# A change to a kernel

A Trainium2 kernel in raw Bass. Each change is traced through the code before it is run; then its result is given, and at the end why.

## The inputs

From the reference program:

~~~python
D_MODEL = 1024
BATCH = 1
SEQ = 512
DEPTH = 1
HEAD_DIM = 64
DSA_HEADS = 8
DSA_Q_RANK = 256
DSA_KV_RANK = 128
IDX_HEADS = 4
IDX_DIM = 64
DSA_TOPK_MAX = 256
MOBA_HEADS = 8
MOBA_BLOCK = 256
MOBA_TOPK = 3
D_FF = 2816
N_MOD = 9
DSA_Q_CHUNK = 128
MOBA_Q_CHUNK = 16
EPS = 1e-6
DSA_WIDTH = DSA_HEADS * HEAD_DIM
MOBA_WIDTH = MOBA_HEADS * HEAD_DIM
IN_SPLITS = (DSA_Q_RANK, DSA_KV_RANK, IDX_DIM, IDX_HEADS, MOBA_WIDTH, MOBA_WIDTH, MOBA_WIDTH, D_MODEL, D_MODEL)
IN_WIDTH = DSA_Q_RANK + DSA_KV_RANK + IDX_DIM + IDX_HEADS + 3 * MOBA_WIDTH + 2 * D_MODEL
kernel_name = "hybrid_dsa_moba_macaron_adaln"
_drawn_inputs = setup_inputs
def setup_inputs(seed: int = 0) -> dict:
    key = jax.random.key(seed)
    ks = jax.random.split(key, 32)
    def nrm(k, shape, scale):
        return jax.random.normal(k, shape, jnp.float32) * scale
    def gain(k, shape):
        return 1.0 + 0.02 * jax.random.normal(k, shape, jnp.float32)
    L = DEPTH
    return {
        "x": nrm(ks[0], (BATCH, SEQ, D_MODEL), 1.0),
        "c": nrm(ks[1], (BATCH, D_MODEL), 1.0),
        "w_ada": nrm(ks[2], (L, D_MODEL, N_MOD * D_MODEL), 0.1 * D_MODEL ** -0.5),
        "b_ada": nrm(ks[3], (L, N_MOD * D_MODEL), 0.01),
        "g_ffn1": gain(ks[4], (L, D_MODEL)),
        "w1_ffn1": nrm(ks[5], (L, D_MODEL, D_FF), D_MODEL ** -0.5),
        "w3_ffn1": nrm(ks[6], (L, D_MODEL, D_FF), D_MODEL ** -0.5),
        "w2_ffn1": nrm(ks[7], (L, D_FF, D_MODEL), D_FF ** -0.5),
        "g_mix": gain(ks[8], (L, D_MODEL)),
        "w_in": nrm(ks[9], (L, D_MODEL, IN_WIDTH), D_MODEL ** -0.5),
        "g_cq": gain(ks[10], (L, DSA_Q_RANK)),
        "g_ckv": gain(ks[11], (L, DSA_KV_RANK)),
        "g_kidx": gain(ks[12], (L, IDX_DIM)),
        "b_kidx": nrm(ks[13], (L, IDX_DIM), 0.01),
        "w_uq": nrm(ks[14], (L, DSA_Q_RANK, DSA_HEADS, HEAD_DIM), DSA_Q_RANK ** -0.5),
        "w_qidx": nrm(ks[15], (L, DSA_Q_RANK, IDX_HEADS, IDX_DIM), DSA_Q_RANK ** -0.5),
        "w_uk": nrm(ks[16], (L, DSA_KV_RANK, DSA_HEADS, HEAD_DIM), DSA_KV_RANK ** -0.5),
        "w_uv": nrm(ks[17], (L, DSA_KV_RANK, DSA_HEADS, HEAD_DIM), DSA_KV_RANK ** -0.5),
        "w_proj_dsa": nrm(ks[18], (L, DSA_WIDTH, D_MODEL), DSA_WIDTH ** -0.5),
        "w_proj_moba": nrm(ks[19], (L, MOBA_WIDTH, D_MODEL), MOBA_WIDTH ** -0.5),
        "w_out": nrm(ks[20], (L, D_MODEL, D_MODEL), D_MODEL ** -0.5),
        "g_ffn2": gain(ks[21], (L, D_MODEL)),
        "w1_ffn2": nrm(ks[22], (L, D_MODEL, D_FF), D_MODEL ** -0.5),
        "w3_ffn2": nrm(ks[23], (L, D_MODEL, D_FF), D_MODEL ** -0.5),
        "w2_ffn2": nrm(ks[24], (L, D_FF, D_MODEL), D_FF ** -0.5),
        "g_final": gain(ks[25], (D_MODEL,)),
    }
def setup_inputs(seed=0):
    import zlib
    import numpy as np
    out = dict(_drawn_inputs(seed))
    spreads = {}
    factors = {'g_ffn1': 2.668, 'g_ckv': 8.0, 'b_kidx': 2.989, 'g_ffn2': 7.078, 'g_final': 2.799}
    for name, (base, spread) in spreads.items():
        noise = np.random.default_rng([zlib.crc32(name.encode()), seed]).standard_normal(out[name].shape)
        drawn = base * np.exp(spread * noise) if base else spread * noise
        out[name] = __import__('jax').numpy.asarray(drawn.astype(out[name].dtype))
    for name, factor in factors.items():
        out[name] = (out[name] * factor).astype(out[name].dtype)
    return out
~~~

## The kernel

This version passes the check below. Parts that the changes do not touch are left out, as marked.

~~~python
from contextlib import ExitStack
import concourse.bass as bass
from concourse import mybir
F32 = mybir.dt.float32
F32R = mybir.dt.float32r
ALU = mybir.AluOpType
ACT = mybir.ActivationFunctionType
AX = mybir.AxisListType
P = 128
SEQ = 512
D_MODEL = 1024
D_FF = 2816
HEADS = 8
HEAD_DIM = 64
IDX_HEADS = 4
TOPK = 128
EPS = 1e-6
KD = D_MODEL // P
KF = D_FF // P
KH = KF // 2
QT = SEQ // P
HP = HEADS // 2
N_MOD = 9
RAW = 4
SPL = 2
U_UP = [0, 108]
U_DOWN = [44, 152]
U_LAT = 60
U_QKV = 64
U_GATE = 76
U_MERGE = 92
U_OUT = 100
QKV_COL = 452
R_BADA, R_G1, R_GM, R_G2, R_GF, R_CQ, R_CKV, R_C, R_GK, R_BK = 0, 72, 80, 88, 96, 104, 106, 107, 115, 116
N_ROWS = 117
ADA_FIRST = 2 * KD
ADA_POOL = 1
ADA_GROUPS = 4
N_ADA = N_MOD * KD - ADA_FIRST
MASKED = -1.0e30
FUTURE = -3.0e38
TAKEN = -3.3e38
def build_layer(nc, x_in, c_in, w_ada, b_ada, g_ffn1, w1_ffn1, w3_ffn1, w2_ffn1, g_mix, w_in, g_cq, g_ckv,
# ... lines 44 to 46 left out
    with ctx:
        base = -(-nc.sbuf_base // 64) * 64
        def at(name, shape, offset, dt=F32):
            return nc.alloc_sbuf_tensor_at(name, [P] + shape, dt, offset=base + offset)
        raw = [at(f"raw{r}", [KH * P], r * 5632) for r in range(RAW)]
# ... lines 52 to 54 left out
        h_hi = at("h_hi", [KD, SEQ], 61440, F32R)
        h_lo = at("h_lo", [KD, SEQ], 77824, F32R)
# ... lines 57 to 60 left out
        nrm = at("nrm", [4, SEQ], big + 81920)
        ada = at("ada", [4, KD, P], big + 98304)
        ada0 = at("ada0", [ADA_GROUPS, KD, 4 * P], big)
# ... lines 64 to 81 left out
        gate = [at(f"gate{g}", [SEQ], big + (75776 + 2048 * g if g < KD else 38912 + 2048 * (g - KD))) for g in range(2 * KD)]
        o_hi = [at(f"o_hi{p}", [SEQ], big + (92160 + 2048 * p if p < HP else 55296 + 2048 * (p - HP)), F32R)
                for p in range(2 * HP)]
        o_lo = [at(f"o_lo{p}", [SEQ], big + (100352 + 2048 * p if p < HP else (24576, 26624, 28672, 108544)[p - HP]), F32R)
                for p in range(2 * HP)]
# ... lines 87 to 100 left out
        ones = at("ones", [P], msc + 512)
        cols = at("cols", [P], msc + 1024)
        rows = at("rows", [P], big + 81920)
        ada_acc = at("ada_acc", [2, P], msc + 1536)
        mods = at("mods", [N_MOD * KD], msc + 2560)
        c_act = at("c_act", [KD], msc + 2880)
        a_mul = at("a_mul", [3, KD], msc + 2944)
# ... lines 108 to 119 left out
        ps = ctx.enter_context(nc.psum_tensor("ps", [P, 8, SEQ], F32))
        B_SUM, B_MOD = 4, 5
        def sem(name):
            return ctx.enter_context(nc.semaphore(name))
        s_in = sem("s_in")
        s_rows = sem("s_rows")
# ... lines 126 to 128 left out
        unit_done = sem("unit_done")
# ... lines 130 to 138 left out
        diag_done = sem("diag_done")
        row_done = sem("row_done")
        rstd_done = sem("rstd_done")
        u_done = sem("u_done")
        hhi_done = sem("hhi_done")
        hlo_done = sem("hlo_done")
        ada0_in = [sem(f"ada0_in{r}") for r in range(ADA_GROUPS)]
        ada_in = [sem(f"ada_in{r}") for r in range(4)]
        ada_step = sem("ada_step")
        ada_sum = sem("ada_sum")
        ada_used = sem("ada_used")
        ada0_sum = sem("ada0_sum")
        dve_ada = sem("dve_ada")
        ada0_prod = sem("ada0_prod")
        ada0_pool = sem("ada0_pool")
        const_done = sem("const_done")
        const_step = sem("const_step")
        mod0_done = sem("mod0_done")
        cols_psum = sem("cols_psum")
        cols_done = sem("cols_done")
        cact_done = sem("cact_done")
# ... lines 160 to 162 left out
        evac = sem("evac")
# ... lines 164 to 193 left out
        mg_free = sem("mg_free")
        mg_y = sem("mg_y")
        yhi_done = sem("yhi_done")
        ylo_done = sem("ylo_done")
# ... lines 198 to 203 left out
        def ktiles(w):
            return w.rearrange("(k p) n -> p k n", p=P)
        w_up = [[ktiles(w1_ffn1[0]), ktiles(w3_ffn1[0])], [ktiles(w1_ffn2[0]), ktiles(w3_ffn2[0])]]
# ... lines 207 to 209 left out
        w_ada_v = ktiles(w_ada[0])
        def nk_of(u):
            return KH if U_DOWN[0] <= u < U_LAT or u >= U_DOWN[1] else KD
        N_UNITS = U_DOWN[1] + 2 * KD
        def done(u):
            return u + 1 + SPL
        def split(u):
            return u + 1 + RAW
        def load_unit(sp, u, j, first, second, nk):
            sp.wait_ge(lo_done, u + 1)
            dst = raw[j][:, 0:nk * P].rearrange("p (k n) -> p k n", k=nk)
            m = first.shape[1]
            sp.dma_start(dst[:, 0:m], first).then_inc(raw_in[j], 16)
            sp.dma_start(dst[:, m:nk], second).then_inc(raw_in[j], 16)
        def load_cols(sp, u, j, w, col, k0, nk):
            m = nk // 2
            load_unit(sp, u, j, w[:, k0:k0 + m, bass.ds(col, P)], w[:, k0 + m:k0 + nk, bass.ds(col, P)], nk)
        def arrivals(u4):
            return 32 * (u4 + 1)
# ... lines 229 to 236 left out
        def hi_u(act, u):
            if u < N_UNITS:
                split_hi(act, u // 4, u % 4, nk_of(u))
        def lo_u(dve, u):
            if u < N_UNITS:
                split_lo(dve, u // 4, u % 4, nk_of(u))
        def mm3(bank, j, kk, rhs_hi, rhs_lo, start, stop):
            hi = w_hi[j % SPL][:, kk * P:(kk + 1) * P]
            lo = w_lo[j % SPL][:, kk * P:(kk + 1) * P]
            nc.tensor.matmul(ps[:, bank, :], hi, rhs_hi, start=start, stop=False)
            nc.tensor.matmul(ps[:, bank, :], hi, rhs_lo, start=False, stop=False)
            return nc.tensor.matmul(ps[:, bank, :], lo, rhs_hi, start=False, stop=stop)
        def unit(bank, j, rhs_hi, rhs_lo, nk=KD, k0=0, start=True, stop=True):
            for kk in range(nk):
                last = mm3(bank, j, kk, rhs_hi[:, k0 + kk, :], rhs_lo[:, k0 + kk, :],
                           start and kk == 0, stop and kk == nk - 1)
            return last
        def act_square(act, n, k):
            act.wait_ge(x_done, KD * n + k + 1)
            if k >= 2:
                act.wait_ge(acc_done, 6 * n + k - 1)
            nc.scalar.activation(tmp[:, k % 2, :], xT[:, k, :], ACT.Square).then_inc(sq_done, 1)
        def dve_square_sum(dve, n, k):
            if not 1 <= k < KD - 1:
                return
            dve.wait_ge(sq_done, KD * n + k + 1)
            if k > 1:
                dve.wait_ge(acc_done, 6 * n + k - 1)
            nc.vector.tensor_tensor(tmp[:, 2, :], tmp[:, 2 if k > 1 else 0, :], tmp[:, k % 2, :], ALU.add)\
                .then_inc(acc_done, 1)
        def pe_token_sums(pe, n):
            pe.wait_ge(acc_done, 6 * (n + 1))
            pe.wait_ge(sq_done, KD * (n + 1))
            for t in range(QT):
                nc.tensor.matmul(ps[:, B_SUM, t:t + 1], tmp[:, 2, t * P:(t + 1) * P], ones[:, 0:1], start=True, stop=False)
                last = nc.tensor.matmul(ps[:, B_SUM, t:t + 1], tmp[:, (KD - 1) % 2, t * P:(t + 1) * P], ones[:, 0:1],
                                        start=False, stop=True)
            last.then_inc(sum_done, 1)
        def pe_sum(pe, n):
            pe_token_sums(pe, n)
            pe.wait_ge(diag_done, n + 1)
            nc.tensor.matmul(ps[:, B_SUM, :], ones[:, :], tmp[:, 3, :], start=True, stop=True).then_inc(row_done, 1)
# ... lines 279 to 281 left out
        def act_sqrt(act, n):
            act.wait_ge(sum_done, n + 1)
            nc.scalar.activation(rtok[:, :], ps[:, B_SUM, 0:QT], ACT.Sqrt, bias=eps[:, :], scale=1.0 / D_MODEL)\
                .then_inc(sqrt_done, 1)
        def dve_diag(dve, dst, r, done_sem, count):
            nc.vector.reciprocal(r, r).then_inc(rstd_done, 1)
            dve.wait_ge(rstd_done, count)
            nc.vector.tensor_tensor(dst.rearrange("p (t n) -> p t n", t=QT), ident[:, :].unsqueeze(1).broadcast_to([P, QT, P]),
                                    r.unsqueeze(2).broadcast_to([P, QT, P]), ALU.mult).then_inc(done_sem, 1)
        def dve_rstd(dve, n):
            dve.wait_ge(sqrt_done, n + 1)
            dve_diag(dve, tmp[:, 3, :], rtok[:, :], diag_done, n + 1 + (2 if n > 1 else 0))
            dve.wait_ge(row_done, n + 1)
        def dve_scaled(n, k):
            nc.vector.scalar_tensor_tensor(nrm[:, k % 4, :], ps[:, B_SUM, :], a_mul[:, n, k:k + 1], xT[:, k, :],
                                           ALU.mult, ALU.mult).then_inc(u_done, 1)
        def dve_low(dve, n, k):
            dve.wait_ge(hhi_done, KD * n + k + 1)
            nc.vector.scalar_tensor_tensor(h_lo[:, k, :], nrm[:, k % 4, :], mods[:, 24 * n + k:24 * n + k + 1],
                                           h_hi[:, k, :].bitcast(F32), ALU.add, ALU.subtract).then_inc(hlo_done, 1)
        def dve_h(dve, n):
            dve_rstd(dve, n)
            dve_scaled(n, 0)
            for k in range(1, KD):
                dve_scaled(n, k)
                dve_low(dve, n, k - 1)
            dve_low(dve, n, KD - 1)
        def act_h(act, n):
            act_sqrt(act, n)
            for k in range(KD):
                act.wait_ge(u_done, KD * n + k + 1)
                nc.scalar.activation(h_hi[:, k, :], nrm[:, k % 4, :], ACT.Identity,
                                     bias=mods[:, 24 * n + k:24 * n + k + 1]).then_inc(hhi_done, 1)
        def sp_ffn(sp, f):
            with sp.Fori(0, KF // 2) as i:
                for j in range(4):
                    load_cols(sp, U_UP[f] + 4 * i + j, j, w_up[f][j % 2], i * (2 * P) + (j // 2) * P, 0, KD)
            with sp.Fori(0, KD // 2) as i:
                for j in range(4):
                    load_cols(sp, U_DOWN[f] + 4 * i + j, j, w_dn[f], i * (2 * P) + (j // 2) * P, (j % 2) * KH, KH)
        def pe_ada(pe, n, slot):
            pe.wait_ge(ada_sum, n + 1)
            nc.tensor.matmul(ps[:, B_MOD, bass.ds(n + ADA_FIRST, 1)], ada_acc[:, slot, :], ones[:, 0:1],
                             start=True, stop=True).then_inc(ada_used, 1)
        def pe_first_pair(pe, u, ready, at_, rhs_hi, rhs_lo):
            lag = 3
            pe.wait_ge(lo_done, split(u))
            for kk in range(KD + lag):
                for q, k in ((0, kk), (1, kk - lag)):
                    if q == 0 and k < KD:
                        pe.wait_ge(ready, at_ + k + 1)
                    if q == 1 and k == 0:
                        pe.wait_ge(lo_done, split(u + 1))
                    if 0 <= k < KD:
                        last = mm3(q, u + q, k, rhs_hi[:, k, :], rhs_lo[:, k, :], k == 0, k == KD - 1)
                        if k == KD - 1:
                            last.then_inc(unit_done, 1)
        def pe_ffn(pe, f):
            def up(i, j):
                pe.wait_ge(lo_done, U_UP[f] + 4 * i + j + 1 + RAW)
                if j % 2 == 0:
                    pe.wait_ge(g_done, KF * f + 2 * i + j // 2 + 1)
                unit(j, j, h_hi, h_lo).then_inc(unit_done, 1)
            pe_first_pair(pe, U_UP[f], hlo_done, KD * 2 * f, h_hi, h_lo)
            for j in range(4):
                if j >= 2:
                    up(0, j)
                if f == 0 and j:
                    pe_ada(pe, j - 1, (j - 1) % 2)
            with pe.Fori(1, KF // 2) as i:
                for j in range(4):
                    up(i, j)
                    if f == 0:
                        pe_ada(pe, 4 * i + j - 1, (j - 1) % 2)
            if f == 0:
                pe_ada(pe, 2 * KF - 1, 1)
            def down(i, with_ada, tiles):
                for j in range(4):
                    pe.wait_ge(lo_done, U_DOWN[f] + 4 * i + j + 1 + RAW)
                    if j % 2 == 0:
                        pe.wait_ge(g_done, KF * (f + 1) + 1)
                        pe.wait_ge(x_done, KD * (1 + 2 * f) + 2 * i + j // 2 - 1)
                    pe.wait_ge(glo_done, KF * f + KH * (j % 2 + 1))
                    unit(j // 2, j, g_hi, g_lo, nk=KH, k0=KH * (j % 2), start=j % 2 == 0, stop=j % 2 == 1)\
                        .then_inc(unit_done, 1)
                    if with_ada:
                        pe.wait_ge(mod_done, 1)
                        pe_ada(pe, 2 * KF + 4 * i + j, j % 2)
                    if j in tiles:
                        pe_token_major(pe, 2 * i + j // 2 - 1, (j // 2 + 1) % 2)
            if f == 0:
                with pe.Fori(0, KD // 2 - 1) as i:
                    down(i, True, ())
                down(KD // 2 - 1, False, ())
            else:
                down(0, False, (2,))
                with pe.Fori(1, KD // 2) as i:
                    down(i, False, (0, 2))
                pe_token_major(pe, KD - 1, (KD - 1) % 2)
# ... lines 381 to 400 left out
        def act_ada(act, n, slot):
            if not isinstance(n, int) or n >= 4:
                act.wait_ge(ada_sum, n - 3)
            act.dma_start(ada[:, slot], w_ada_v[:, :, bass.ds(n * P + ADA_FIRST * P, P)]).then_inc(ada_in[slot], 16)
# ... lines 405 to 415 left out
        def pairs(eng, f, step):
            with eng.Fori(0, KF // 2 - 1) as i:
                step(eng, f, i, 0, KD)
                step(eng, f, i, 1, KD)
            step(eng, f, KF // 2 - 1, 0, KD)
            step(eng, f, KF // 2 - 1, 1, KH)
        def act_down(act, f):
            for d in range(KD):
                hi_u(act, U_DOWN[f] + 2 * d + 2)
                if f == 0 and d < 4:
                    act_ada(act, 2 * KF + 4 + 2 * d, (2 * d) % 4)
                    act_ada(act, 2 * KF + 5 + 2 * d, (2 * d + 1) % 4)
                if d == KD - 1:
                    act_warm(act, ACT.Sqrt)
                act_square(act, 1 + 2 * f, d)
                if f:
                    act_final(act, d)
                hi_u(act, U_DOWN[f] + 2 * d + 3)
# ... lines 434 to 444 left out
        def residual(dve, n, d, bank):
            nc.vector.scalar_tensor_tensor(xT[:, d, :], ps[:, bank, :], o_mul[:, n, d:d + 1], xT[:, d, :],
                                           ALU.mult, ALU.add).then_inc(x_done, 1)
        def dve_down(dve, f):
            if f == 0:
                dve_gate(dve)
            for d in range(KD):
                lo_u(dve, U_DOWN[f] + 2 * d + 2)
                dve.wait_ge(unit_done, done(U_DOWN[f] + 2 * d + 1))
                residual(dve, 2 * f, d, d % 2)
                dve_square_sum(dve, 1 + 2 * f, d - 1)
                lo_u(dve, U_DOWN[f] + 2 * d + 3)
        def dve_gate(dve):
            dve.wait_ge(ada_used, 2 + 2 * KF)
            nc.vector.tensor_tensor(mods[:, 16:24], ps[:, B_MOD, 16:24], cols[:, 16:24], ALU.add).then_inc(mod_done, 1)
            dve.wait_ge(mod_done, 1)
            nc.vector.tensor_scalar(o_mul[:, 0, :], mods[:, 16:24], 0.5, 0.5, ALU.mult, ALU.add).then_inc(mod_done, 1)
            dve.wait_ge(mod_done, 2)
        def dve_mods(dve):
            dve.wait_ge(ada_used, 2 + N_MOD * KD - ADA_FIRST)
            nc.vector.tensor_tensor(mods[:, 24:72], ps[:, B_MOD, 24:72], cols[:, 24:72], ALU.add).then_inc(mod_done, 1)
            dve.wait_ge(mod_done, 3)
            nc.vector.tensor_scalar(o_mul[:, 1, :], mods[:, 40:48], 1.0, None, ALU.add).then_inc(mod_done, 1)
            nc.vector.tensor_scalar(o_mul[:, 2, :], mods[:, 64:72], 0.5, 0.5, ALU.mult, ALU.add).then_inc(mod_done, 1)
            for n, r in ((1, R_GM), (2, R_G2)):
                nc.vector.scalar_tensor_tensor(a_mul[:, n, :], mods[:, 24 * n + 8:24 * n + 16], 1.0, cols[:, r:r + KD],
                                               ALU.add, ALU.mult).then_inc(mod_done, 1)
            dve.wait_ge(mod_done, 7)
        steps = [(b, hp, e, c) for b in range(2) for hp in range(HP) for e in range(2) for c in range(QT)]
        NST = len(steps)
        B_S, B_T, B_O = (0, 1), (2, 3), (6, 7)
        GATE_TILES = 2 * KD * KD
        gate_tiles, given = [], 0
        for n in range(NST + 4):
            take = min(3 if n < NST // 2 else 1, GATE_TILES - given)
            gate_tiles.append(range(given, given + take))
            given += take
        assert given == GATE_TILES
        def gates_ended(n):
            return [i // KD for i in gate_tiles[n] if i % KD == KD - 1] if 0 <= n < NST + 4 else []
        block = ctx.enter_context(nc.Block())
        @block.sync
        def _(sp):
            for t in range(QT):
                sp.dma_start(x_tok[:, t, :], x_in[0, t * P:(t + 1) * P, :]).then_inc(s_in, 16)
            for r in range(ADA_GROUPS):
                for half in range(2):
                    c = half * D_MODEL + r * 2 * P
                    sp.dma_start(ada0[:, r, :, half * 2 * P:(half + 1) * 2 * P], w_ada_v[:, :, c:c + 2 * P])\
                        .then_inc(ada0_in[r], 16)
            sp_ffn(sp, 0)
            for q in range(4):
                load_cols(sp, U_LAT + q, q, w_in_v, q * P, 0, KD)
            for q in range(4):
                load_cols(sp, U_QKV + q, q, w_in_v, QKV_COL + q * P, 0, KD)
            sp.wait_ge(unit_done, done(U_LAT - 1))
            sp.dma_start(s_uq[:], w_uq[0].rearrange("(k p) h d -> p k (h d)", p=P)).then_inc(small_in, 16)
            sp.dma_start(s_qidx[:], w_qidx[0].rearrange("(k p) h d -> p k (h d)", p=P)).then_inc(small_in, 16)
            sp.dma_start(s_uk[:], w_uk[0].rearrange("p h d -> p (h d)")).then_inc(small_in, 16)
            sp.dma_start(s_uv[:], w_uv[0].rearrange("p h d -> p (h d)")).then_inc(small_in, 16)
            with sp.Fori(0, 6) as i:
                for j in range(4):
                    load_cols(sp, U_QKV + 4 + 4 * i + j, j, w_in_v, i * (4 * P) + (QKV_COL + (4 + j) * P), 0, KD)
            for q in range(KD):
                load_unit(sp, U_MERGE + q, q % 4, w_pd_v[:, :, q * P:(q + 1) * P], w_pm_v[:, :, q * P:(q + 1) * P], KD)
            for q in range(KD):
                load_cols(sp, U_OUT + q, q % 4, w_out_v, q * P, 0, KD)
            sp_ffn(sp, 1)
            for t in range(QT):
                sp.wait_ge(fin_act if t % 2 == 0 else fin_dve, t // 2 + 1)
                sp.dma_start(out[0, t * P:(t + 1) * P, :], out_tok[:, t, :]).then_inc(s_out, 16)
            sp.wait_ge(s_out, 16 * QT)
        @block.tensor
        def _(pe):
            pe.sem_inc(unit_done, SPL)
            pe.sem_inc(ada_used, 2)
            pe.wait_ge(s_rows, 16 * 12)
            pe.wait_ge(const_done, 2)
            nc.tensor.transpose(ps[:, B_MOD, 0:N_ROWS], rows[0:N_ROWS, :], ident[0:N_ROWS, 0:N_ROWS]).then_inc(cols_psum, 1)
            pe.wait_ge(s_in, 16 * QT)
            for k in range(KD):
                bank = (0, 1, 2, 3)[k % 4]
                if k >= 4:
                    pe.wait_ge(x_done, k - 3)
                for t in range(QT):
                    last = nc.tensor.transpose(ps[:, bank, t * P:(t + 1) * P], x_tok[:, t, k * P:(k + 1) * P], ident[:, :])
                last.then_inc(xt_psum, 1)
            pe_sum(pe, 0)
            for r in range(ADA_GROUPS):
                if r == ADA_POOL:
                    pe.wait_ge(ada0_pool, 3)
                else:
                    pe.wait_ge(dve_ada, KD * (r + 1 if r < ADA_POOL else r))
                if r:
                    pe.wait_ge(mod0_done, 3 * r)
                for q in range(4):
                    n = (q // 2) * KD + 2 * r + q % 2
                    last = nc.tensor.matmul(ps[:, B_MOD, n:n + 1], ada0[:, r, 0 if r == ADA_POOL else KD - 1, q * P:(q + 1) * P], ones[:, 0:1],
                                            start=True, stop=True)
                last.then_inc(ada0_sum, 1)
            pe.wait_ge(mod0_done, 3 * ADA_GROUPS)
            pe_ffn(pe, 0)
            pe_sum(pe, 1)
            def single(u):
                pe.wait_ge(lo_done, split(u))
                if u >= U_LAT + 4:
                    pe.wait_ge(evac, u - U_LAT - 3)
                for kk in range(KD):
                    last = mm3(u % 4, u, kk, h_hi[:, kk, :], h_lo[:, kk, :], kk == 0, kk == KD - 1)
                last.then_inc(unit_done, 1)
            pe_first_pair(pe, U_LAT, hlo_done, KD, h_hi, h_lo)
            single(U_LAT + 2)
            single(U_LAT + 3)
            single(U_QKV)
            single(U_QKV + 1)
            pe.wait_ge(lsq_done, 3)
            for t in range(QT):
# ... lines 562 to 565 left out
            last.then_inc(lat_psum, 1)
            pe.wait_ge(evac, 4)
            for t in range(QT):
                last = nc.tensor.transpose(ps[:, 7, t * 68:(t + 1) * 68], kiw[0:68, t * P:(t + 1) * P], ident[0:68, 0:68])
# ... lines 570 to 572 left out
            for r in range(2):
                pe.wait_ge(lat_diag, r + 1)
                nc.tensor.matmul(ps[:, 4 + 2 * r, :], ones[:, :], lat_r[:, r, :], start=True, stop=True).then_inc(lat_row, 1)
            for q in range(4, 6):
                single(U_QKV + q)
# ... lines 578 to 664 left out
                for i in gate_tiles[n][2:]:
                    gate_tile(i)
                if 3 <= n < NST + 3:
                    values(n - 3)
            for q in range(KD):
                pe.wait_ge(lo_done, split(U_MERGE + q))
                if q >= 2:
                    pe.wait_ge(mg_free, 2 * (q - 1))
                for half in (1, 0):
                    for kk in range(HP):
                        tile = (1 - half) * HP + kk
                        pe.wait_ge(olo_done, 2 * HP if half == 0 else HP)
                        last = mm3(2 * (q % 2) + half, q, half * HP + kk, o_hi[tile][:, :], o_lo[tile][:, :], kk == 0, kk == HP - 1)
                last.then_inc(unit_done, 1)
            pe.wait_ge(mg_free, 2 * KD - 2)
            pe_first_pair(pe, U_OUT, ylo_done, 0, h_hi, h_lo)
            for q in range(2, KD):
                pe.wait_ge(lo_done, split(U_OUT + q))
                if q < 4:
                    pe.wait_ge(mg_free, 2 * KD)
                else:
                    pe.wait_ge(x_done, 2 * KD + q - 3)
                unit(q % 4, q, h_hi, h_lo).then_inc(unit_done, 1)
            pe_sum(pe, 2)
            pe_ffn(pe, 1)
            pe_token_sums(pe, 3)
        @block.scalar
        def _(act):
            for r, src in ((R_BADA, b_ada), (R_G1, g_ffn1), (R_GM, g_mix), (R_G2, g_ffn2), (R_CQ, g_cq), (R_CKV, g_ckv),
                           (R_C, c_in)):
                v = src[0].rearrange("(r n) -> r n", n=P)
                act.dma_start(rows[r:r + v.shape[0], :], v).then_inc(s_rows, 16)
            act.dma_start(rows[R_GF:R_GF + KD, :], g_final.rearrange("(r n) -> r n", n=P)).then_inc(s_rows, 16)
            for r, src in ((R_GK, g_kidx), (R_BK, b_kidx)):
                for half in range(2):
                    act.dma_start(rows[r:r + 1, 64 * half:64 * half + 64], src).then_inc(s_rows, 16)
            act.wait_ge(cols_done, 1)
            nc.scalar.activation(c_act[:, :], cols[:, R_C:R_C + KD], ACT.Silu).then_inc(cact_done, 1)
            for k in range(KD):
                act.wait_ge(xt_psum, k + 1)
                nc.scalar.activation(xT[:, k, :], ps[:, k % 4, :], ACT.Copy).then_inc(x_done, 1)
                if k:
                    act_square(act, 0, k - 1)
            act_square(act, 0, KD - 1)
            act_sqrt(act, 0)
            act.wait_ge(ada0_in[ADA_POOL], 32)
            for k in range(KD):
                nc.scalar.activation(ada0[:, ADA_POOL, k, :], ada0[:, ADA_POOL, k, :], ACT.Copy, scale=c_act[:, k:k + 1])\
                    .then_inc(ada0_prod, 1)
            for k in range(KD):
                if k == 4:
                    hi_u(act, 0)
                    hi_u(act, 1)
                act.wait_ge(u_done, k + 1)
                nc.scalar.activation(h_hi[:, k, :], nrm[:, k % 4, :], ACT.Identity, bias=mods[:, k:k + 1]).then_inc(hhi_done, 1)
                if k == 3:
                    for n in range(4):
                        act_ada(act, n, n)
            pairs(act, 0, act_pair)
            act_down(act, 0)
            act_h(act, 1)
            def copy_out(u, dst, func=ACT.Copy, scale=1.0):
                act.wait_ge(unit_done, done(u))
                nc.scalar.activation(dst, ps[:, u % 4, :], func, scale=scale).then_inc(evac, 1)
            lat = [cq[:, 0, :], cq[:, 1, :], ckv[:, :], kiw[:, :]]
            for q in range(16):
# ... lines 731 to 740 left out
                if q == 6:
                    act.wait_ge(lat_psum, 1)
                    for r, width in ((0, 256), (1, P)):
                        nc.scalar.activation(lat_rt[:, r, :], ps[:, 4, r * QT:(r + 1) * QT], ACT.Sqrt, bias=eps[:, :],
                                             scale=1.0 / width).then_inc(lat_act, 1)
                    act.wait_ge(lat_dve, 10)
                    nc.scalar.activation(k_rstd[:, :, 0], k_rstd[:, :, 0], ACT.Sqrt).then_inc(lat_act, 1)
# ... lines 748 to 804 left out
            for t in (0, 2):
                nc.scalar.activation(out_tok[:, t, :], out_tok[:, t, :], ACT.Copy, scale=rtok[:, t:t + 1]).then_inc(fin_act, 1)
        @block.vector
        def _(dve):
# ... lines 809 to 811 left out
            nc.vector.memset(eps[:, :], EPS)
            nc.vector.memset(ones[:, :], 1.0).then_inc(const_done, 1)
            dve.wait_ge(cols_psum, 1)
            nc.vector.tensor_copy(cols[:, 0:N_ROWS], ps[:, B_MOD, 0:N_ROWS]).then_inc(cols_done, 1)
            dve.wait_ge(cact_done, 1)
            for k in range(1, KD - 1):
                dve_square_sum(dve, 0, k)
            for r in range(ADA_GROUPS):
                own = r if r < ADA_POOL else r - 1
                if r != ADA_POOL:
                    dve.wait_ge(ada0_in[r], 32)
                    nc.vector.tensor_scalar(ada0[:, r, 0, :], ada0[:, r, 0, :], c_act[:, 0:1], None, ALU.mult)\
                        .then_inc(dve_ada, 1)
                for k in range(1, KD if r != ADA_POOL else 1):
                    dve.wait_ge(dve_ada, KD * own + k)
                    nc.vector.scalar_tensor_tensor(ada0[:, r, k, :], ada0[:, r, k, :], c_act[:, k:k + 1], ada0[:, r, k - 1, :],
                                                   ALU.mult, ALU.add).then_inc(dve_ada, 1)
                if r == 0:
                    dve_rstd(dve, 0)
                if r == 3:
                    lo_u(dve, 0)
                    lo_u(dve, 1)
                dve.wait_ge(ada0_sum, r + 1)
                k = 2 * r
                nc.vector.tensor_tensor(mods[:, KD + k:KD + k + 2], ps[:, B_MOD, KD + k:KD + k + 2], cols[:, KD + k:KD + k + 2],
                                        ALU.add).then_inc(mod0_done, 1)
                nc.vector.tensor_tensor(mods[:, k:k + 2], ps[:, B_MOD, k:k + 2], cols[:, k:k + 2], ALU.add).then_inc(mod0_done, 1)
                dve.wait_ge(mod0_done, 3 * r + 1)
                nc.vector.scalar_tensor_tensor(a_mul[:, 0, k:k + 2], mods[:, KD + k:KD + k + 2], 1.0,
                                               cols[:, R_G1 + k:R_G1 + k + 2], ALU.add, ALU.mult).then_inc(mod0_done, 1)
                dve.wait_ge(mod0_done, 3 * r + 3)
                for kk in range(k, k + 2):
                    dve_scaled(0, kk)
                    if kk:
                        dve_low(dve, 0, kk - 1)
            dve_low(dve, 0, KD - 1)
            pairs(dve, 0, dve_pair)
            dve_down(dve, 0)
            dve_mods(dve)
            dve_h(dve, 1)
            for q in range(4):
                lo_u(dve, U_LAT + q + 2)
# ... lines 854 to 863 left out
            dve.wait_ge(lat_dve, 9)
            nc.vector.tensor_scalar(k_rstd[:, :, 0], mean[:, :, 1], EPS, None, ALU.add).then_inc(lat_dve, 1)
            lo_u(dve, U_QKV + 4)
            dve.wait_ge(lat_act, 3)
# ... lines 868 to 973 left out
                    lo_u(dve, U_GATE + g + 2)
            for q in range(KD):
                lo_u(dve, U_MERGE + q + 2)
                dve.wait_ge(unit_done, done(U_MERGE + q))
                dve.wait_ge(sg_done, 2 * q + 2)
                m = mrg[:, q % 2]
                nc.vector.tensor_tensor(m[:, 0, :], ps[:, 2 * (q % 2), :], gate[q][:, :], ALU.mult).then_inc(mg_free, 1)
                nc.vector.tensor_tensor(m[:, 1, :], ps[:, 2 * (q % 2) + 1, :], gate[KD + q][:, :], ALU.mult).then_inc(mg_free, 1)
                dve.wait_ge(mg_free, 2 * q + 2)
                nc.vector.tensor_tensor(m[:, 2, :], m[:, 0, :], m[:, 1, :], ALU.add).then_inc(mg_y, 1)
                dve.wait_ge(yhi_done, q + 1)
                nc.vector.tensor_tensor(h_lo[:, q, :], m[:, 2, :], h_hi[:, q, :].bitcast(F32), ALU.subtract).then_inc(ylo_done, 1)
            for q in range(KD):
                dve.wait_ge(unit_done, done(U_OUT + q))
                residual(dve, 1, q, q % 4)
                dve_square_sum(dve, 2, q - 1)
                lo_u(dve, U_OUT + q + 2)
            dve_h(dve, 2)
            pairs(dve, 1, dve_pair)
            dve_down(dve, 1)
            dve.wait_ge(sqrt_done, 4)
# ... lines 995 to 997 left out
            for t in (1, 3):
                nc.vector.tensor_scalar(out_tok[:, t, :], out_tok[:, t, :], rtok[:, t:t + 1], None, ALU.mult).then_inc(fin_dve, 1)
        @block.gpsimd
        def _(pool):
            nc.gpsimd.memset(ident[:, :], 1.0).then_inc(const_step, 1)
            pool.wait_ge(const_step, 1)
            nc.gpsimd.affine_select(out=ident[:, :], in_=ident[:, :], compare_op=ALU.is_equal, fill=0.0, base=0,
                                    pattern=[[-1, P]], channel_multiplier=1).then_inc(const_done, 1)
            def column_tile(a, last_out, step, at_, wait_last=None):
                nc.gpsimd.tensor_tensor(a, a, c_act[:, :].unsqueeze(2).broadcast_to([P, KD, P]), ALU.mult)\
                    .then_inc(step, 1)
                for r, m in enumerate((4, 2)):
                    pool.wait_ge(step, at_ + r + 1)
                    nc.gpsimd.tensor_tensor(a[:, 0:m, :], a[:, 0:m, :], a[:, m:2 * m, :], ALU.add).then_inc(step, 1)
                pool.wait_ge(step, at_ + 3)
                if wait_last is not None:
                    pool.wait_ge(*wait_last)
                return nc.gpsimd.tensor_tensor(last_out, a[:, 0, :], a[:, 1, :], ALU.add)
            pool.wait_ge(ada0_prod, KD)
            for r, m in enumerate((4, 2, 1)):
                if r:
                    pool.wait_ge(ada0_pool, r)
                a = ada0[:, ADA_POOL]
                nc.gpsimd.tensor_tensor(a[:, 0:m, :], a[:, 0:m, :], a[:, m:2 * m, :], ALU.add).then_inc(ada0_pool, 1)
            def chunk(i, n, j, arrival):
                pool.wait_ge(ada_in[j], arrival)
                column_tile(ada[:, j], ada_acc[:, j % 2, :], ada_step, 3 * n, (ada_used, n + 1)).then_inc(ada_sum, 1)
            with pool.Fori(0, KF // 2) as i:
                for j in range(4):
                    chunk(i, 4 * i + j, j, 16 * i + 16)
            with pool.Fori(0, KD // 2 - 1) as i:
                for j in range(4):
                    chunk(i, 2 * KF + 4 * i + j, j, 16 * i + (16 * KF // 2 + 16))
            pool.wait_ge(x_done, 2 * KD)
            nc.gpsimd.iota(dist[:, :], pattern=[[1, SEQ]], base=P - SEQ, channel_multiplier=-1,
                           allow_small_or_imprecise_dtypes=True).then_inc(dist_done, 1)
            pool.wait_ge(dist_done, 1)
            nc.gpsimd.affine_select(out=dist[:, :], in_=dist[:, :], compare_op=ALU.is_ge, fill=MASKED, base=SEQ - P,
                                    pattern=[[-1, SEQ]], channel_multiplier=1).then_inc(dist_done, 1)
            for r, src in enumerate((cq[:, 0, :], cq[:, 1, :], ckv[:, :])):
                pool.wait_ge(evac, r + 1)
                nc.gpsimd.tensor_tensor(lat_sq[:, r, :], src, src, ALU.mult).then_inc(lsq_done, 1)
            pool.wait_ge(is_acc, 3 * IDX_HEADS)
            for c in range(1, QT):
                d = score[:, c - 1, c * P:(c + 1) * P]
                nc.gpsimd.affine_select(out=d, in_=d, compare_op=ALU.is_ge, fill=FUTURE, base=0, pattern=[[-1, P]],
                                        channel_multiplier=1).then_inc(causal_done, 1)
_INS = ["x", "c", "w_ada", "b_ada", "g_ffn1", "w1_ffn1", "w3_ffn1", "w2_ffn1", "g_mix", "w_in", "g_cq", "g_ckv",
        "g_kidx", "b_kidx", "w_uq", "w_qidx", "w_uk", "w_uv", "w_proj_dsa", "w_proj_moba", "w_out", "g_ffn2",
        "w1_ffn2", "w3_ffn2", "w2_ffn2", "g_final"]
def kernel(**inputs):
# ... lines 1049 to 1054 left out
    for name in _INS:
        a = _np.ascontiguousarray(inputs[name])
        arrays[f"in_{name}"] = a
        args.append(nc.dram_tensor(f"in_{name}", a.shape, _mybir.dt.from_np(a.dtype), kind="ExternalInput").ap())
    args.append(nc.dram_tensor("out_x", inputs["x"].shape, _mybir.dt.float32, kind="ExternalOutput").ap())
# ... lines 1060 to 1063 left out
~~~

## The check

Each version is built for the chip and then run in the instruction-level simulator with its race detector on. The run must end, and the outputs must be finite and agree with the reference within bounds. A version can fail by a data race, a semaphore race, a deadlock, NaN or inf, wrong values, a read of memory that it has not written, or a refusal by the build. The simulator fills memory that was never written with NaN and refuses most reads of bytes that still belong to an earlier tile.

## Change 1, to the kernel above

~~~diff
--- before.py
+++ after.py
@@ -34,7 +34,6 @@
 R_BADA, R_G1, R_GM, R_G2, R_GF, R_CQ, R_CKV, R_C, R_GK, R_BK = 0, 72, 80, 88, 96, 104, 106, 107, 115, 116
 N_ROWS = 117
 ADA_FIRST = 2 * KD
-ADA_POOL = 1
 ADA_GROUPS = 4
 N_ADA = N_MOD * KD - ADA_FIRST
 MASKED = -1.0e30
@@ -142,15 +141,13 @@
         u_done = sem("u_done")
         hhi_done = sem("hhi_done")
         hlo_done = sem("hlo_done")
-        ada0_in = [sem(f"ada0_in{r}") for r in range(ADA_GROUPS)]
+        ada0_in = [[sem(f"ada0_in{r}_{half}") for half in range(2)] for r in range(ADA_GROUPS)]
         ada_in = [sem(f"ada_in{r}") for r in range(4)]
         ada_step = sem("ada_step")
         ada_sum = sem("ada_sum")
         ada_used = sem("ada_used")
         ada0_sum = sem("ada0_sum")
         dve_ada = sem("dve_ada")
-        ada0_prod = sem("ada0_prod")
-        ada0_pool = sem("ada0_pool")
         const_done = sem("const_done")
         const_step = sem("const_step")
         mod0_done = sem("mod0_done")
@@ -312,8 +309,12 @@
                 act.wait_ge(u_done, KD * n + k + 1)
                 nc.scalar.activation(h_hi[:, k, :], nrm[:, k % 4, :], ACT.Identity,
                                      bias=mods[:, 24 * n + k:24 * n + k + 1]).then_inc(hhi_done, 1)
-        def sp_ffn(sp, f):
-            with sp.Fori(0, KF // 2) as i:
+        def load_rows(eng, vectors):
+            for r, src in vectors:
+                v = src[0].rearrange("(r n) -> r n", n=P)
+                eng.dma_start(rows[r:r + v.shape[0], :], v).then_inc(s_rows, 16)
+        def sp_ffn(sp, f, first):
+            with sp.Fori(first, KF // 2) as i:
                 for j in range(4):
                     load_cols(sp, U_UP[f] + 4 * i + j, j, w_up[f][j % 2], i * (2 * P) + (j // 2) * P, 0, KD)
             with sp.Fori(0, KD // 2) as i:
@@ -323,7 +324,7 @@
             pe.wait_ge(ada_sum, n + 1)
             nc.tensor.matmul(ps[:, B_MOD, bass.ds(n + ADA_FIRST, 1)], ada_acc[:, slot, :], ones[:, 0:1],
                              start=True, stop=True).then_inc(ada_used, 1)
-        def pe_first_pair(pe, u, ready, at_, rhs_hi, rhs_lo):
+        def pe_first_pair(pe, u, ready, at_, bank=0):
             lag = 3
             pe.wait_ge(lo_done, split(u))
             for kk in range(KD + lag):
@@ -333,7 +334,7 @@
                     if q == 1 and k == 0:
                         pe.wait_ge(lo_done, split(u + 1))
                     if 0 <= k < KD:
-                        last = mm3(q, u + q, k, rhs_hi[:, k, :], rhs_lo[:, k, :], k == 0, k == KD - 1)
+                        last = mm3(bank + q, u + q, k, h_hi[:, k, :], h_lo[:, k, :], k == 0, k == KD - 1)
                         if k == KD - 1:
                             last.then_inc(unit_done, 1)
         def pe_ffn(pe, f):
@@ -342,7 +343,7 @@
                 if j % 2 == 0:
                     pe.wait_ge(g_done, KF * f + 2 * i + j // 2 + 1)
                 unit(j, j, h_hi, h_lo).then_inc(unit_done, 1)
-            pe_first_pair(pe, U_UP[f], hlo_done, KD * 2 * f, h_hi, h_lo)
+            pe_first_pair(pe, U_UP[f], hlo_done, KD * 2 * f)
             for j in range(4):
                 if j >= 2:
                     up(0, j)
@@ -473,6 +474,7 @@
         steps = [(b, hp, e, c) for b in range(2) for hp in range(HP) for e in range(2) for c in range(QT)]
         NST = len(steps)
         B_S, B_T, B_O = (0, 1), (2, 3), (6, 7)
+        OUT_BANK = (2, 3, 0, 1)
         GATE_TILES = 2 * KD * KD
         gate_tiles, given = [], 0
         for n in range(NST + 4):
@@ -482,17 +484,31 @@
         assert given == GATE_TILES
         def gates_ended(n):
             return [i // KD for i in gate_tiles[n] if i % KD == KD - 1] if 0 <= n < NST + 4 else []
+        def mod0_col(r):
+            return (KD if r % 2 == 0 else 0) + 4 * (r // 2)
+        def mod0_before(r):
+            return 3 * (r // 2) + 2 * (r % 2)
         block = ctx.enter_context(nc.Block())
         @block.sync
         def _(sp):
+            load_rows(sp, ((R_C, c_in), (R_BADA, b_ada), (R_G1, g_ffn1), (R_GM, g_mix), (R_G2, g_ffn2)))
             for t in range(QT):
                 sp.dma_start(x_tok[:, t, :], x_in[0, t * P:(t + 1) * P, :]).then_inc(s_in, 16)
-            for r in range(ADA_GROUPS):
+            def ada_group(r):
+                c = (r // 2) * 4 * P + (D_MODEL if r % 2 == 0 else 0)
                 for half in range(2):
-                    c = half * D_MODEL + r * 2 * P
-                    sp.dma_start(ada0[:, r, :, half * 2 * P:(half + 1) * 2 * P], w_ada_v[:, :, c:c + 2 * P])\
-                        .then_inc(ada0_in[r], 16)
-            sp_ffn(sp, 0)
+                    k = half * KD // 2
+                    sp.dma_start(ada0[:, r, k:k + KD // 2, :], w_ada_v[:, k:k + KD // 2, c:c + 4 * P])\
+                        .then_inc(ada0_in[r][half], 16)
+            ada_group(0)
+            ada_group(1)
+            for j in range(2):
+                load_cols(sp, j, j, w_up[0][j], 0, 0, KD)
+            ada_group(2)
+            ada_group(3)
+            for j in range(2):
+                load_cols(sp, 2 + j, 2 + j, w_up[0][j], P, 0, KD)
+            sp_ffn(sp, 0, 1)
             for q in range(4):
                 load_cols(sp, U_LAT + q, q, w_in_v, q * P, 0, KD)
             for q in range(4):
@@ -509,7 +525,7 @@
                 load_unit(sp, U_MERGE + q, q % 4, w_pd_v[:, :, q * P:(q + 1) * P], w_pm_v[:, :, q * P:(q + 1) * P], KD)
             for q in range(KD):
                 load_cols(sp, U_OUT + q, q % 4, w_out_v, q * P, 0, KD)
-            sp_ffn(sp, 1)
+            sp_ffn(sp, 1, 0)
             for t in range(QT):
                 sp.wait_ge(fin_act if t % 2 == 0 else fin_dve, t // 2 + 1)
                 sp.dma_start(out[0, t * P:(t + 1) * P, :], out_tok[:, t, :]).then_inc(s_out, 16)
@@ -531,18 +547,15 @@
                 last.then_inc(xt_psum, 1)
             pe_sum(pe, 0)
             for r in range(ADA_GROUPS):
-                if r == ADA_POOL:
-                    pe.wait_ge(ada0_pool, 3)
-                else:
-                    pe.wait_ge(dve_ada, KD * (r + 1 if r < ADA_POOL else r))
+                pe.wait_ge(dve_ada, KD * (r + 1))
                 if r:
-                    pe.wait_ge(mod0_done, 3 * r)
+                    pe.wait_ge(mod0_done, mod0_before(r - 1) + 1)
                 for q in range(4):
-                    n = (q // 2) * KD + 2 * r + q % 2
-                    last = nc.tensor.matmul(ps[:, B_MOD, n:n + 1], ada0[:, r, 0 if r == ADA_POOL else KD - 1, q * P:(q + 1) * P], ones[:, 0:1],
+                    n = mod0_col(r) + q
+                    last = nc.tensor.matmul(ps[:, B_MOD, n:n + 1], ada0[:, r, KD - 1, q * P:(q + 1) * P], ones[:, 0:1],
                                             start=True, stop=True)
                 last.then_inc(ada0_sum, 1)
-            pe.wait_ge(mod0_done, 3 * ADA_GROUPS)
+            pe.wait_ge(mod0_done, mod0_before(ADA_GROUPS))
             pe_ffn(pe, 0)
             pe_sum(pe, 1)
             def single(u):
@@ -552,7 +565,7 @@
                 for kk in range(KD):
                     last = mm3(u % 4, u, kk, h_hi[:, kk, :], h_lo[:, kk, :], kk == 0, kk == KD - 1)
                 last.then_inc(unit_done, 1)
-            pe_first_pair(pe, U_LAT, hlo_done, KD, h_hi, h_lo)
+            pe_first_pair(pe, U_LAT, hlo_done, KD)
             single(U_LAT + 2)
             single(U_LAT + 3)
             single(U_QKV)
@@ -668,32 +681,30 @@
                     values(n - 3)
             for q in range(KD):
                 pe.wait_ge(lo_done, split(U_MERGE + q))
-                if q >= 2:
+                if q < 2:
+                    pe.wait_ge(evac, 31 + q)
+                else:
                     pe.wait_ge(mg_free, 2 * (q - 1))
                 for half in (1, 0):
                     for kk in range(HP):
                         tile = (1 - half) * HP + kk
                         pe.wait_ge(olo_done, 2 * HP if half == 0 else HP)
-                        last = mm3(2 * (q % 2) + half, q, half * HP + kk, o_hi[tile][:, :], o_lo[tile][:, :], kk == 0, kk == HP - 1)
+                        last = mm3(4 * half + q % 2, q, half * HP + kk, o_hi[tile][:, :], o_lo[tile][:, :], kk == 0, kk == HP - 1)
                 last.then_inc(unit_done, 1)
-            pe.wait_ge(mg_free, 2 * KD - 2)
-            pe_first_pair(pe, U_OUT, ylo_done, 0, h_hi, h_lo)
+            pe_first_pair(pe, U_OUT, ylo_done, 0, OUT_BANK[0])
             for q in range(2, KD):
                 pe.wait_ge(lo_done, split(U_OUT + q))
                 if q < 4:
                     pe.wait_ge(mg_free, 2 * KD)
                 else:
                     pe.wait_ge(x_done, 2 * KD + q - 3)
-                unit(q % 4, q, h_hi, h_lo).then_inc(unit_done, 1)
+                unit(OUT_BANK[q % 4], q, h_hi, h_lo).then_inc(unit_done, 1)
             pe_sum(pe, 2)
             pe_ffn(pe, 1)
             pe_token_sums(pe, 3)
         @block.scalar
         def _(act):
-            for r, src in ((R_BADA, b_ada), (R_G1, g_ffn1), (R_GM, g_mix), (R_G2, g_ffn2), (R_CQ, g_cq), (R_CKV, g_ckv),
-                           (R_C, c_in)):
-                v = src[0].rearrange("(r n) -> r n", n=P)
-                act.dma_start(rows[r:r + v.shape[0], :], v).then_inc(s_rows, 16)
+            load_rows(act, ((R_CQ, g_cq), (R_CKV, g_ckv)))
             act.dma_start(rows[R_GF:R_GF + KD, :], g_final.rearrange("(r n) -> r n", n=P)).then_inc(s_rows, 16)
             for r, src in ((R_GK, g_kidx), (R_BK, b_kidx)):
                 for half in range(2):
@@ -707,19 +718,15 @@
                     act_square(act, 0, k - 1)
             act_square(act, 0, KD - 1)
             act_sqrt(act, 0)
-            act.wait_ge(ada0_in[ADA_POOL], 32)
             for k in range(KD):
-                nc.scalar.activation(ada0[:, ADA_POOL, k, :], ada0[:, ADA_POOL, k, :], ACT.Copy, scale=c_act[:, k:k + 1])\
-                    .then_inc(ada0_prod, 1)
-            for k in range(KD):
-                if k == 4:
+                act.wait_ge(u_done, k + 1)
+                act.wait_ge(mod0_done, mod0_before(2 if k < 4 else 4))
+                nc.scalar.activation(h_hi[:, k, :], nrm[:, k % 4, :], ACT.Identity, bias=mods[:, k:k + 1]).then_inc(hhi_done, 1)
+                if k == 3:
                     hi_u(act, 0)
                     hi_u(act, 1)
-                act.wait_ge(u_done, k + 1)
-                nc.scalar.activation(h_hi[:, k, :], nrm[:, k % 4, :], ACT.Identity, bias=mods[:, k:k + 1]).then_inc(hhi_done, 1)
-                if k == 3:
-                    for n in range(4):
-                        act_ada(act, n, n)
+            for n in range(4):
+                act_ada(act, n, n)
             pairs(act, 0, act_pair)
             act_down(act, 0)
             act_h(act, 1)
@@ -817,34 +824,34 @@
             for k in range(1, KD - 1):
                 dve_square_sum(dve, 0, k)
             for r in range(ADA_GROUPS):
-                own = r if r < ADA_POOL else r - 1
-                if r != ADA_POOL:
-                    dve.wait_ge(ada0_in[r], 32)
-                    nc.vector.tensor_scalar(ada0[:, r, 0, :], ada0[:, r, 0, :], c_act[:, 0:1], None, ALU.mult)\
-                        .then_inc(dve_ada, 1)
-                for k in range(1, KD if r != ADA_POOL else 1):
-                    dve.wait_ge(dve_ada, KD * own + k)
-                    nc.vector.scalar_tensor_tensor(ada0[:, r, k, :], ada0[:, r, k, :], c_act[:, k:k + 1], ada0[:, r, k - 1, :],
-                                                   ALU.mult, ALU.add).then_inc(dve_ada, 1)
+                for k in range(KD):
+                    if k % 4 == 0:
+                        dve.wait_ge(ada0_in[r][k // 4], 16)
+                    if k == 0:
+                        nc.vector.tensor_scalar(ada0[:, r, 0, :], ada0[:, r, 0, :], c_act[:, 0:1], None, ALU.mult)\
+                            .then_inc(dve_ada, 1)
+                    else:
+                        dve.wait_ge(dve_ada, KD * r + k)
+                        nc.vector.scalar_tensor_tensor(ada0[:, r, k, :], ada0[:, r, k, :], c_act[:, k:k + 1],
+                                                       ada0[:, r, k - 1, :], ALU.mult, ALU.add).then_inc(dve_ada, 1)
                 if r == 0:
                     dve_rstd(dve, 0)
-                if r == 3:
+                dve.wait_ge(ada0_sum, r + 1)
+                n, k = mod0_col(r), 4 * (r // 2)
+                nc.vector.tensor_tensor(mods[:, n:n + 4], ps[:, B_MOD, n:n + 4], cols[:, n:n + 4], ALU.add).then_inc(mod0_done, 1)
+                if r % 2 == 0:
+                    dve.wait_ge(mod0_done, mod0_before(r) + 1)
+                    nc.vector.scalar_tensor_tensor(a_mul[:, 0, k:k + 4], mods[:, n:n + 4], 1.0,
+                                                   cols[:, R_G1 + k:R_G1 + k + 4], ALU.add, ALU.mult).then_inc(mod0_done, 1)
+                    dve.wait_ge(mod0_done, mod0_before(r) + 2)
+                    for kk in range(k, k + 4):
+                        dve_scaled(0, kk)
+                else:
+                    for kk in range(k, k + 4):
+                        dve_low(dve, 0, kk)
+                if r == 1:
                     lo_u(dve, 0)
                     lo_u(dve, 1)
-                dve.wait_ge(ada0_sum, r + 1)
-                k = 2 * r
-                nc.vector.tensor_tensor(mods[:, KD + k:KD + k + 2], ps[:, B_MOD, KD + k:KD + k + 2], cols[:, KD + k:KD + k + 2],
-                                        ALU.add).then_inc(mod0_done, 1)
-                nc.vector.tensor_tensor(mods[:, k:k + 2], ps[:, B_MOD, k:k + 2], cols[:, k:k + 2], ALU.add).then_inc(mod0_done, 1)
-                dve.wait_ge(mod0_done, 3 * r + 1)
-                nc.vector.scalar_tensor_tensor(a_mul[:, 0, k:k + 2], mods[:, KD + k:KD + k + 2], 1.0,
-                                               cols[:, R_G1 + k:R_G1 + k + 2], ALU.add, ALU.mult).then_inc(mod0_done, 1)
-                dve.wait_ge(mod0_done, 3 * r + 3)
-                for kk in range(k, k + 2):
-                    dve_scaled(0, kk)
-                    if kk:
-                        dve_low(dve, 0, kk - 1)
-            dve_low(dve, 0, KD - 1)
             pairs(dve, 0, dve_pair)
             dve_down(dve, 0)
             dve_mods(dve)
@@ -977,15 +984,15 @@
                 dve.wait_ge(unit_done, done(U_MERGE + q))
                 dve.wait_ge(sg_done, 2 * q + 2)
                 m = mrg[:, q % 2]
-                nc.vector.tensor_tensor(m[:, 0, :], ps[:, 2 * (q % 2), :], gate[q][:, :], ALU.mult).then_inc(mg_free, 1)
-                nc.vector.tensor_tensor(m[:, 1, :], ps[:, 2 * (q % 2) + 1, :], gate[KD + q][:, :], ALU.mult).then_inc(mg_free, 1)
+                nc.vector.tensor_tensor(m[:, 0, :], ps[:, q % 2, :], gate[q][:, :], ALU.mult).then_inc(mg_free, 1)
+                nc.vector.tensor_tensor(m[:, 1, :], ps[:, 4 + q % 2, :], gate[KD + q][:, :], ALU.mult).then_inc(mg_free, 1)
                 dve.wait_ge(mg_free, 2 * q + 2)
                 nc.vector.tensor_tensor(m[:, 2, :], m[:, 0, :], m[:, 1, :], ALU.add).then_inc(mg_y, 1)
                 dve.wait_ge(yhi_done, q + 1)
                 nc.vector.tensor_tensor(h_lo[:, q, :], m[:, 2, :], h_hi[:, q, :].bitcast(F32), ALU.subtract).then_inc(ylo_done, 1)
             for q in range(KD):
                 dve.wait_ge(unit_done, done(U_OUT + q))
-                residual(dve, 1, q, q % 4)
+                residual(dve, 1, q, OUT_BANK[q % 4])
                 dve_square_sum(dve, 2, q - 1)
                 lo_u(dve, U_OUT + q + 2)
             dve_h(dve, 2)
@@ -1013,12 +1020,6 @@
                 if wait_last is not None:
                     pool.wait_ge(*wait_last)
                 return nc.gpsimd.tensor_tensor(last_out, a[:, 0, :], a[:, 1, :], ALU.add)
-            pool.wait_ge(ada0_prod, KD)
-            for r, m in enumerate((4, 2, 1)):
-                if r:
-                    pool.wait_ge(ada0_pool, r)
-                a = ada0[:, ADA_POOL]
-                nc.gpsimd.tensor_tensor(a[:, 0:m, :], a[:, 0:m, :], a[:, m:2 * m, :], ALU.add).then_inc(ada0_pool, 1)
             def chunk(i, n, j, arrival):
                 pool.wait_ge(ada_in[j], arrival)
                 column_tile(ada[:, j], ada_acc[:, j % 2, :], ada_step, 3 * n, (ada_used, n + 1)).then_inc(ada_sum, 1)
~~~

### Trace

1. The hunks in order.
 - `ADA_POOL` goes. `ada0_in` becomes a 4x2 table of semaphores. `ada0_prod` and `ada0_pool` go.
 - `load_rows` is new and writes `rows`, incrementing `s_rows`. `sp_ffn` takes `first`.
 - `pe_first_pair` takes `bank` and fixes its operands to `h_hi`, `h_lo`.
 - `OUT_BANK`, `mod0_col` and `mod0_before` are new.
 - SP: five row loads, `ada0` groups cut by k half, weight units 0 and 1 placed between groups 1 and 2, and units 2 and 3 after group 3.
 - PE: group waits and columns in bank 5, merge banks, `evac` waits, output banks, and a dropped `mg_free` wait.
 - ACT: fewer row loads, no `ada0` product, a `mod0_done` wait, and moved `hi_u` and `act_ada`.
 - DVE: group loop rewritten, merge and residual banks changed. Pool: the group-1 tree is removed.

2. Row loads. SP issues 5, and ACT issues 2 + 1 (`g_final`) + 4 = 7, so 12 in all. PE waits `s_rows` at `16 * 12`, the full total, so arrival order between the queues is irrelevant. Row ranges are unchanged and disjoint.

3. Weight units. The hand-written loads give j=0: w1 column 0; j=1: w3 column 0; j=2: w1 column 128; j=3: w3 column 128. The old trip i=0 gave the same four. `load_unit` waits `lo_done` at u+1 ≤ 4, and the offset RAW=4 in `split(u)` implies a start of 4, though the line that sets it is left out. `Fori(1, 11)` continues with units 4..43. The second FFN passes `first=0`. Each `raw_in[j]` still gets 32 per unit, so no count moves.

4. `ada0` columns. r=0: c=1024, column tiles 8..11, and `mod0_col`=8. r=1: c=0, tiles 0..3, col 0. r=2: c=1536, tiles 12..15, col 12. r=3: c=512, tiles 4..7, col 4. `a_mul` reads `cols[R_G1+k]` with k=0 and then 4. All sixteen columns are covered once.

5. Arrivals and products. Halves cover k 0..3 and 4..7, each with its own semaphore. DVE waits 16 at k=0 and at k=4, so each wait means that one whole DMA, as the Trainium skill's DMA page requires of the full increment. Products at r: `dve_ada` reaches 8(r+1), and each step waits 8r+k before reading slice k-1. PE waits 8(r+1). At r=3, k=7 the wait is 31 and PE's is 32.

6. `mod0_done`. `mod0_before` gives 0, 2, 3, 5, 6 for r=0..4. DVE increments 2, 1, 2, 1. DVE's waits are 1, 2 at r=0 and 4, 5 at r=2. PE waits 1 (r=1), 3 (r=2), 4 (r=3) and 6 at the end. Does PE write bank 5 while DVE reads it? Each PE value is the increment of the previous group's `mods` add, DVE's only bank 5 read in that group. `dve_scaled` reads bank 4. The Trainium skill's PSUM page treats a bank shared by two engines at once as a collision, and these waits keep the engines apart.

7. Does `dve_low` read `mods` stale at r=1? No DVE wait follows that add directly, and the Trainium skill's VectorE page says the drain does not make a same-engine read-after-write safe. `dve_low(0)` waits `hhi_done` 1; ACT raises that only after `act.wait_ge(mod0_done, 3)`, which is the r=1 add. For k=4..7 ACT waits 6, the r=3 add. The chain through ACT closes it, and ACT's own bias read too.

8. `nrm` slots. r=0 writes slots 0..3. r=2 writes them again for k=4..7; before that DVE has passed `hhi_done` 4 in r=1, so ACT's reads ended, and DVE's own reads in r=1 are covered by its `dve_ada` waits in r=2, on increments of products issued after them. `rows` shares those bytes, but `cols_psum` was awaited before `cols` was copied, so PE had finished reading them.

9. Is there a cycle around the early splits? DVE runs `lo_u` 0, 1 after r=1. ACT's `hi_u` 0, 1 come after h_hi k=3, which needs `u_done` 4 (r=0) and `mod0_done` 3 (r=1), both already given. The raw loads depend on nothing later. ACT then waits `u_done` 5, given by DVE at r=2 after `lo_u`. PE's groups 2 and 3 have no wait of their own on splits; they come after them through DVE's `dve_ada`. There is no cycle on the printed lines; `split_hi`/`split_lo` bodies are left out.

10. Pool lost its wait on `ada0_prod`. Who orders its read of `c_act`? Its first chunk waits `ada_in[0]` 16; that DMA is issued by ACT after `u_done` waits, which follow DVE's `cact_done` wait. So `c_act` is ordered before it. `ada` is now filled later than before, so no earlier reader of its bytes is newly exposed. The removed Pool adds on `ada0` are replaced by DVE ones, with PE reading slice KD-1 for every r.

11. Merge banks. half 1 uses bank 4+q%2, half 0 bank q%2; DVE reads `ps[q%2]` with `gate[q]` and `ps[4+q%2]` with `gate[KD+q]`, the same pairing as before. q=2 waits `mg_free` 2, both reads of q=0; q=7 waits 12, both reads of q=5. Same bank pairs.

12. First use of 4 and 5. PE waits `evac` 31 at q=0 and 32 at q=1. `copy_out` for 16 units (60..75) gives 16, and 16 gate units (76..91) would give 32. Gate 14 is the 31st and gate 15 the 32nd, fitting an alternation 4, 5. The `gate_tile` body and gate evacuation are left out, so the bank rule is not shown; the total of 32 agrees with the unit counts. Banks 0 and 1 were score banks. Half 0 follows the wait for all `2 * HP` outputs, and the last outputs need the last scores consumed.

13. Output banks. The first pair writes 2 and 3, which merge no longer touches, so the removed `mg_free` 14 wait guarded nothing there. Their last users were the transposes, consumed before the final values. q=2, 3 write 0, 1 after `mg_free` 16, all merge reads. q=4 writes bank 2 after `x_done` 17 = 16 + residual 0, which reads `OUT_BANK[0]`=2. q=7 writes bank 1 after 20, residual 3 on bank 1. `pe_sum(2)` uses bank 4 long after `mg_free` 16. FFN2's first pair on 0, 1 waits `hlo_done` 17, after all residuals.

14. `pe_first_pair` callers: FFN with bank 0, latent with bank 0, output with bank 2; all passed `h_hi`, `h_lo` before, so the operands match.

15. Weighing. No fault is found in printed lines. The riskiest new access is merge writing banks 4 and 5 after the gates, closed by `pe.wait_ge(evac, 31 + q)` as far as the counts show. Next is `dve_low` reading `mods`, closed by ACT's `mod0_done` wait. The forecast is a pass.

Verdict before the run: it passes the check (chance of passing: 87 in 100).

### Result

The version passed the check.

## Why change 1 passed

A near version failed with a semaphore race:

~~~text
SemaphoreRace: DVE (I-5136) waits for semaphore $124 ada0_in0 >= 16, which can be met by SP (I-160) (incremented it to 16) and also by SP (I-161) (incremented it to 32): on hardware the wait may pass after either.
~~~

From that version to this one:

~~~diff
--- before.py
+++ after.py
@@ -142,5 +142,5 @@
         hhi_done = sem("hhi_done")
         hlo_done = sem("hlo_done")
-        ada0_in = [sem(f"ada0_in{r}") for r in range(ADA_GROUPS)]
+        ada0_in = [[sem(f"ada0_in{r}_{half}") for half in range(2)] for r in range(ADA_GROUPS)]
         ada_in = [sem(f"ada_in{r}") for r in range(4)]
         ada_step = sem("ada_step")
@@ -500,5 +500,5 @@
                     k = half * KD // 2
                     sp.dma_start(ada0[:, r, k:k + KD // 2, :], w_ada_v[:, k:k + KD // 2, c:c + 4 * P])\
-                        .then_inc(ada0_in[r], 16)
+                        .then_inc(ada0_in[r][half], 16)
             ada_group(0)
             ada_group(1)
@@ -827,5 +827,5 @@
                 for k in range(KD):
                     if k % 4 == 0:
-                        dve.wait_ge(ada0_in[r], 16 * (1 + k // 4))
+                        dve.wait_ge(ada0_in[r][k // 4], 16)
                     if k == 0:
                         nc.vector.tensor_scalar(ada0[:, r, 0, :], ada0[:, r, 0, :], c_act[:, 0:1], None, ALU.mult)\
~~~

The easiest place to break was the handover of each `ada0` group to DVE. SP issues two DMAs per group, one per half of k. DVE starts on k 0..3 while the second half may still be in flight.

Each half now has its own semaphore: `.then_inc(ada0_in[r][half], 16)` is met by `dve.wait_ge(ada0_in[r][k // 4], 16)`. Each semaphore gets one DMA's 16 and no more, so the wait can mean only that DMA.

The near version sent both halves to `ada0_in[r]` and waited `16 * (1 + k // 4)`. The message names that pair for r=0: the wait for 16 "can be met by SP (I-160)" and "also by SP (I-161)".

The deciding rule stands in the message and in the Trainium skill's DMA page. A DMA's 16 is made of increments from engines that finish independently, and two DMAs in flight on one semaphore can fill a partial count together. On a chip the near version could thus read slices 0..3 before they had all landed.

The kernel before the change also put two DMAs on `ada0_in[r]`, but its consumers waited for 32, the full total, which needs both.

The trace in hindsight. The forecast was right. Step 5 decided it: "each with its own semaphore", so a wait of 16 means one whole DMA.

Step 7 has a false phrase: "No DVE wait follows that add directly". The next DVE instruction after the r=1 add is `dve.wait_ge(hhi_done, 1)` in `dve_low`. The step then uses that wait correctly, through ACT's `mod0_done` wait of 3.

Step 12 guessed the gate bank alternation and the `evac` counts. Step 13's "consumed before the final values" rests on left-out lines. Step 9 leaves the split bodies open and step 3 the line that starts `lo_done`. The pass shows that the simulator found no race or deadlock in any of these, though not the reasons.

To carry over. When a load is cut into two DMAs, the second ordered neither after the first's increments nor after the consumer's wait, and the consumer starts on the first part, check that each part has its own semaphore; there one shared semaphore serves only a wait for the full total of both.
